# A change to a kernel

A Trainium2 kernel in Tile. Each change is traced through the code before it is run; then its result is given, and at the end why.

## The inputs

From the reference program:

~~~python
D_MODEL = 1024
BATCH = 1
SEQ = 256
DEPTH = 1
DEC_BATCH = 1
DEC_SEQ = 4096
PAST_LEN = 512
GRID_W = 64
CHUNK = 128
ROWS_PER_CHUNK = CHUNK // GRID_W
D_MIX = D_MODEL
D_A = D_MIX // 2
D_B = D_MIX - D_A
HEAD_A = 64
H_A = D_A // HEAD_A
H_B = 8
HEAD_B = D_B // H_B
LORA_W = 64
LORA_A = 64
D_IN = 3 * D_A + D_A + 2 * LORA_W + 2 * LORA_A + 3 * D_B
NORM_EPS = 1e-6
GN_EPS = 6.4e-4
DECAY_OFFSET = 0.5
L2_EPS = 1e-12
kernel_name = 'bidir_rwkv7_chunk_gmlp_hybrid_step'
_drawn_inputs = setup_inputs
def setup_inputs(seed: int = 0) -> dict:
    key = jax.random.key(seed)
    ks = jax.random.split(key, 32)
    f32 = jnp.float32
    nrm = lambda k, shape, s: s * jax.random.normal(k, shape, f32)
    st_shape = (DEC_BATCH, DEPTH, H_A, HEAD_A, HEAD_A)
    return {
        'x_prompt': nrm(ks[0], (BATCH, SEQ, D_MODEL), 1.0),
        'x_sample': nrm(ks[1], (DEC_BATCH, DEC_SEQ, D_MODEL), 1.0),
        'c': nrm(ks[2], (DEC_BATCH, D_MODEL), 1.0),
        'state_fwd': nrm(ks[3], st_shape, 1.0),
        'state_bwd': nrm(ks[4], st_shape, 1.0),
        'c_ctx': nrm(ks[5], (D_MODEL,), 1.0),
        'ln_pre': 1.0 + nrm(ks[6], (DEPTH, D_MODEL), 0.05),
        'ln_post': 1.0 + nrm(ks[7], (DEPTH, D_MODEL), 0.05),
        'w_mod': nrm(ks[8], (DEPTH, D_MODEL, 3 * D_MODEL), 0.5 * D_MODEL ** -0.5),
        'b_mod': nrm(ks[9], (DEPTH, 3 * D_MODEL), 0.02),
        'w_in': nrm(ks[10], (DEPTH, D_MODEL, D_IN), D_MODEL ** -0.5),
        'ts_mu': 0.25 + nrm(ks[11], (DEPTH, 2, 3 * D_A), 0.1),
        'w0': nrm(ks[12], (DEPTH, 2, D_A), 0.5),
        'w_up': nrm(ks[13], (DEPTH, 2, LORA_W, D_A), 0.5 * LORA_W ** -0.5),
        'a0': nrm(ks[14], (DEPTH, 2, D_A), 0.2),
        'a_up': nrm(ks[15], (DEPTH, 2, LORA_A, D_A), 0.5 * LORA_A ** -0.5),
        'k_k': 0.85 + nrm(ks[16], (DEPTH, 2, D_A), 0.05),
        'k_a': 1.0 + nrm(ks[17], (DEPTH, 2, D_A), 0.05),
        'r_k': nrm(ks[18], (DEPTH, 2, H_A, HEAD_A), 0.1),
        'gn_w': 1.0 + nrm(ks[19], (DEPTH, D_A), 0.05),
        'gn_b': nrm(ks[20], (DEPTH, D_A), 0.02),
        'sgu_ln_g': 1.0 + nrm(ks[21], (DEPTH, D_B), 0.05),
        'sgu_ln_b': nrm(ks[22], (DEPTH, D_B), 0.02),
        'w_s': nrm(ks[23], (DEPTH, H_B, CHUNK, CHUNK), CHUNK ** -0.5),
        'b_s': 1.0 + nrm(ks[24], (DEPTH, H_B, CHUNK), 0.1),
        'w_out': nrm(ks[25], (DEPTH, D_MIX, D_MODEL), D_MIX ** -0.5),
    }
def setup_inputs(seed=0):
    import zlib
    import numpy as np
    out = dict(_drawn_inputs(seed))
    spreads = {}
    factors = {'state_fwd': 8.0,
     'state_bwd': 8.0,
     'ln_post': 3.847,
     'gn_w': 7.265,
     'gn_b': 40.31,
     'sgu_ln_g': 6.514,
     'sgu_ln_b': 36.21,
     'b_s': 3.208,
     'r_k': 3.412}
    for name, (base, spread) in spreads.items():
        noise = np.random.default_rng([zlib.crc32(name.encode()), seed]).standard_normal(out[name].shape)
        drawn = base * np.exp(spread * noise) if base else spread * noise
        out[name] = __import__('jax').numpy.asarray(drawn.astype(out[name].dtype))
    for name, factor in factors.items():
        out[name] = (out[name] * factor).astype(out[name].dtype)
    return out
~~~

## The kernel

This version passes the check below. Parts that the changes do not touch are left out, as marked.

~~~python
import math
from contextlib import ExitStack
import concourse.bass as bass
import concourse.tile as tile
from concourse import mybir
F32 = mybir.dt.float32
BF = mybir.dt.bfloat16
F32R = mybir.dt.float32r
AF = mybir.ActivationFunctionType
ALU = mybir.AluOpType
PSUM = bass.MemoryType.PSUM
DRAM = bass.MemoryType.DRAM
DM = 1024
NK = 8
# ... lines 15 to 19 left out
Z_A, WD, U_, VB, Z_B = 1536, 2048, 2304, 2816, 3328
class Mixer:
    def __init__(self, tc, ctx, io, ts_, tp_):
        self.tc, self.nc, self.ctx, self.io = tc, tc.nc, ctx, io
        self.TS, self.TP = ts_, tp_
        self.NT = ts_ + tp_
    def pool(self, ctx, name, bufs=1, space=None):
        kw = {} if space is None else {"space": space}
        return ctx.enter_context(self.tc.tile_pool(name=name, bufs=bufs, **kw))
    def constants(self):
        nc, io = self.nc, self.io
        cp = self.cp = self.pool(self.ctx, "const")
        self.dp = self.pool(self.ctx, "dram", space=DRAM)
        self.wA = self.pool(self.ctx, "wA", bufs=16)
# ... lines 34 to 40 stand in the diff
        self.d_zs = d.tile([NT, 512], F32, name="d_zs")
        self.d_mb = d.tile([512, NT], F32, name="d_mb")
        self.d_yf = d.tile([NT, 512], F32, name="d_yf")
        self.d_bf = d.tile([NT, 8], F32, name="d_bf")
        self.ones = cp.tile([128, 128], F32, name="ones")
        nc.vector.memset(self.ones, 1.0)
        self.ident = cp.tile([128, 128], F32, name="ident")
        nc.gpsimd.affine_select(
            self.ident, self.ones, pattern=[[-1, 128]], compare_op=ALU.is_equal,
            fill=0.0, base=0, channel_multiplier=1,
        )
        self.vT = cp.tile([128, 112], F32, name="vT")
# ... lines 53 to 70 stand in the diff
                nc.sync.dma_start(rows[at : at + n, :], src)
                at += n
            load(io["c"].rearrange("b (k p) -> (b k) p", p=128), 8)
# ... lines 74 to 83 left out
            assert at == 112
            pt = pp.tile([128, 512], F32, name="pt")
            nc.tensor.transpose(pt[:, :112], rows, self.ident[:112, :112])
# ... lines 87 to 121 stand in the diff
        out += [(self.TS + t, m, 1) for t in range(0, self.TP, m)]
        return out
    def xrows(self, t, n):
        if t < self.TS:
            return self.io["x_sample"][0, t : t + n, :]
        return self.io["x_prompt"][0, t - self.TS : t - self.TS + n, :]
    def rsqrt(self, out, x, eps):
# ... lines 129 to 221 stand in the diff
                        for d in range(2):
                            nc.sync.dma_start(
                                self.d_lora[2 * i + d, 0:64, t0 : t0 + n], o[64 * d : 64 * d + 64, :n]
# ... lines 225 to 292 stand in the diff
            for half in range(2):
                ps = pp.tile([128, 512], F32, name="tr", tag="tr")
                for g4 in range(4):
                    nc.tensor.transpose(ps[:, 128 * g4 : 128 * g4 + 128], wsn[:, 4 * half + g4, :], self.ident)
                nc.vector.tensor_copy(wsT[:, 4 * half : 4 * half + 4, :].rearrange("p a b -> p (a b)"), ps)
            gh = st.tile([128, 4], F32, name="gh")
            nc.vector.tensor_scalar_mul(gh, self.vT[:, 104:108], 0.5)
            E = st.tile([128, 4, 128], F32, name="E")
            ps = pp.tile([128, 512], F32, name="tr", tag="tr")
            for g in range(8):
                o = ps[64 * (g % 2) : 64 * (g % 2) + 64, 128 * (g // 2) : 128 * (g // 2) + 128]
# ... lines 304 to 312 stand in the diff
                    for nm in ("v", "z"):
                        ps = acc[nm] = pp.tile([128, 512], F32, name="acc", tag="acc", bufs=4)
                        for k in range(NK):
# ... lines 316 to 322 stand in the diff
                    th = op.tile([128, 512], F32, name="th", tag="th")
                    nc.scalar.activation(th, z, AF.Tanh, scale=0.5)
                    nc.vector.scalar_tensor_tensor(th, th, 1.0, z, op0=ALU.add, op1=ALU.mult)
                    nc.sync.dma_start(self.d_zs[t0 + 128 * i : t0 + 128 * i + 128, :], th)
                    s6 = self.stat.tile([128, 6], F32, name="s6", tag="s6")
                    mv = self.stat.tile([128, 2], F32, name="mv", tag="mv")
# ... lines 329 to 332 left out
                    nc.vector.scalar_tensor_tensor(
                        rb[:, 1:2], mv[:, 0:1], -1.0, rb[:, 0:1], op0=ALU.mult, op1=ALU.mult
                    )
                    vn = op.tile([128, 512], F32, name="vn", tag="vn")
                    nc.scalar.activation(vn, v, AF.Identity, bias=rb[:, 1:2], scale=rb[:, 0:1])
                    ms = pp.tile([128, 512], F32, name="mix", tag="mix")
                    for g in range(8):
                        nc.tensor.matmul(
# ... lines 341 to 359 stand in the diff
        self.dq = self.pool(ctx, f"dq{d}", bufs=3, space=DRAM)
        self.wup = st.tile([65, 2, 512], F32, name="wup")
        for i, (w, b) in enumerate((("w_up", "w0"), ("a_up", "a0"))):
            nc.sync.dma_start(self.wup[0:64, i, :], io[w][0, d])
            nc.sync.dma_start(self.wup[64:65, i, :], io[b][0, d : d + 1, :])
        self.mask = st.tile([128, 2, 2, 64], F32, name="mask")
        sg = 1 if d == 0 else -1
        for pi in range(2):
            for sl in range(2):
                for half in range(2):
                    nc.gpsimd.affine_select(
                        self.mask[64 * half : 64 * half + 64, pi, sl, :], self.ones[64 * half : 64 * half + 64, 0:64],
                        pattern=[[sg, 64]], compare_op=ALU.is_ge, fill=0.0,
                        base=0 if sl == pi else -1, channel_multiplier=-sg,
# ... lines 374 to 387 left out
        rk = self.vT[:, 72 + 4 * d : 76 + 4 * d]
        for hh in range(2):
# ... lines 390 to 411 left out
        for hh in range(2):
# ... lines 413 to 416 left out
        ps = self.px.tile([128, 512], F32, name="us", tag="us")
# ... lines 418 to 420 left out
    def store_state(self, dst):
        nc = self.nc
        ps = self.px.tile([128, 512], F32, name="us", tag="us")
# ... lines 424 to 427 left out
        for hh in range(2):
            nc.sync.dma_start(
                dst.rearrange("(p h) v k -> h v p k", h=2)[hh],
                t[64 * hh : 64 * hh + 64, :, 64 * hh : 64 * hh + 64],
            )
    def prep(self, t0, pp):
        nc, d = self.nc, self.d
# ... lines 435 to 450 stand in the diff
            ps = pp.tile([128, 512], F32, name="prep", tag="prep")
            for p in range(4):
                nc.tensor.matmul(
# ... lines 454 to 456 left out
            pz.append(ps.rearrange("p (a b) -> p a b", a=4))
        on = 1 if d == 0 else 0
        ex = 1 - on
        inc8 = lambda t, o: t.rearrange("p (a c) s -> p a c s", c=2)[:, :, :, o : o + 64]
        nc.scalar.activation(inc8(self.inc, on), c4(pz[0]), AF.Tanh, scale=0.5)
        th = s1.tile([128, 4, 128], F32, name="tha", tag="tha")
        nc.scalar.activation(fl(th), fl(pz[1]), AF.Tanh, scale=0.5)
# ... lines 464 to 471 left out
        gc = s2.tile([128, 4, 2], F32, name="gc", tag="gc", bufs=3)
        e = 64 if d == 0 else 0
        nc.gpsimd.tensor_copy(gc, G.rearrange("p (a c) s -> p a c s", c=2)[:, :, :, e])
        Z = s2.tile([128, 4, 256], F32, name="Z", tag="Z", bufs=3)
        X = s1.tile([128, 4, 256], F32, name="X", tag="X")
# ... lines 477 to 487 left out
        nc.vector.scalar_tensor_tensor(mid(X), c4(th), 1.0, c4(kn), op0=ALU.add, op1=ALU.mult)
        nc.vector.tensor_mul(out(X), c4(q), inc8(Gi, on))
        nc.gpsimd.tensor_mul(fl(q), fl(q), fl(r))
        AB = s2.tile([128, 2, 8, 128], F32, name="AB", tag="AB", bufs=3)
        dA = self.dq.tile([4, 8, 32, 32], F32, name="dA", tag="dA")
        for pi in range(2):
# ... lines 494 to 510 left out
        pb = pp.tile([128, 512], F32, name="prep", tag="prep")
        for p in range(4):
            nc.tensor.matmul(pb[:, 2 * p : 2 * p + 2], q[:, p, :], self.rkb[:, p, :], start=True, stop=True)
        bo = s2.tile([128, 8], F32, name="bo", tag="bo", bufs=3)
        nc.vector.tensor_copy(bo, pb[:, 0:8])
        Ab = s1.tile([128, 32, 32], F32, name="Ab", tag="Ab")
# ... lines 517 to 523 stand in the diff
        AB, Ab = P["AB"], P["Ab"]
        TP = s1.tile([128, 8, 32], F32, name="TP", tag="TP")
        nc.gpsimd.tensor_copy(TP, self.eye)
        tm = s1.tile([128, 8, 32], F32, name="tm", tag="tm")
        for s in (range(31) if d == 0 else range(31, 0, -1)):
            js = slice(0, s // 4 + 1) if d == 0 else slice(s // 4, 8)
            tt = slice(s + 1, 32) if d == 0 else slice(0, s)
# ... lines 531 to 545 left out
        for pi in range(2):
# ... lines 547 to 556 left out
        for pi in range(2):
            pa = self.px.tile([128, 256], F32, name="pt", tag="pt")
            b = 64 * (1 - pi) + 32 * i1
            c = 64 * (1 - pi) + 32 * i2
            for qd in range(2):
                hs = slice(4 * qd, 4 * qd + 4)
                nc.tensor.matmul(
# ... lines 564 to 566 left out
                    tile_position=(b, 0),
                )
            pav = pa.rearrange("p (a h t) -> p a h t", a=2, h=4)
            for h4 in range(4):
                sl = slice(32 * h4, 32 * h4 + 32)
                nc.vector.transpose(W1[sl, 2 * pi : 2 * pi + 2], pav[sl, :, h4, :])
        pb = self.px.tile([128, 512], F32, name="pt", tag="pt")
        for pi in range(2):
            b = 64 * (1 - pi) + 32 * i1
            for qd in range(2):
                o = pb[b : b + 32, 128 * qd : 128 * qd + 128]
                nc.tensor.matmul(
                    o, W1[:, 2 * pi + qd, :], self.bd[:, 2 * pi + qd].rearrange("p a b -> p (a b)"),
                    start=True, stop=True, tile_position=(0, b),
                )
            nc.scalar.mul(
                Tt[b : b + 32, :, 32 * i2 : 32 * i2 + 32],
                pb[b : b + 32, :256].rearrange("p (a b) -> p a b", a=8), -1.0,
            )
# ... lines 586 to 592 stand in the diff
            for p in range(4):
                nc.tensor.transpose(
# ... lines 595 to 608 stand in the diff
        for i in range(-2, n):
            if i >= 0:
                before(order[i])
                self.scan(order[i], Ps[i], sink)
                tail = after(i, order[i], Ps[i])
            if 0 <= i + 1 < n:
                self.rows(Ps[i + 1], pp)
# ... lines 616 to 621 left out
    def scan(self, t0, P, sink):
        nc, d = self.nc, self.d
        Z, AB, tk, UV, Tt, gc = (P[n] for n in ("Z", "AB", "tk", "UV", "Tt", "gc"))
        S = self.S
        for pi in ((0, 1) if d == 0 else (1, 0)):
# ... lines 627 to 639 left out
            xs = self.s1.tile([128, 512], F32, name="xs", tag="xs")
# ... lines 641 to 649 left out
            for h in range(8):
                p, hh = h % 4, h // 4
# ... lines 652 to 655 left out
            for hh in range(2):
                sl = slice(64 * hh, 64 * hh + 64)
# ... lines 658 to 660 left out
            for h in range(8):
                nc.tensor.matmul(
                    xy[r, hs[h]], AB[:, pi, h, r], UV[:, pi, hs[h]],
                    start=False, stop=True, skip_group_check=True, tile_position=(0, 64 * pi),
                )
            sink(pi, r, xy)
    def phase2(self):
# ... lines 668 to 689 stand in the diff
                        wh, wl = ws[2 * j + b]
# ... lines 691 to 697 stand in the diff
                    nc.sync.dma_start(s, self.d_s[128 * j : 128 * j + 128, t0 : t0 + n])
                    th = op.tile([128, 256], F32, name="th", tag="th")
                    nc.scalar.activation(th, ps[:, 1, :], AF.Tanh, scale=0.5)
                    nc.vector.scalar_tensor_tensor(th, th, 1.0, ps[:, 1, :], op0=ALU.add, op1=ALU.mult)
                    nc.gpsimd.tensor_mul(s, s, th)
# ... lines 703 to 718 left out
    def phase3(self):
        nc, io = self.nc, self.io
        with ExitStack() as ctx:
# ... lines 722 to 729 left out
                    pg = pp.tile([128, 512], F32, name="acc", tag="acc")
# ... lines 731 to 742 left out
            nc.scalar.dma_start(gnb, io["gn_b"].to_broadcast([128, 512]))
            ws = {}
            for q in range(4):
                for half in range(2):
                    src = io["w_out"][0, 256 * q : 256 * q + 256, 512 * half : 512 * half + 512]
                    ws[q, half] = self.split_w(
# ... lines 749 to 760 stand in the diff
            def finish(t0, y, bv):
                s6 = self.stat.tile([128, 8, 6], F32, name="s68", tag="s68")
                mv = self.stat.tile([128, 8, 2], F32, name="mv8", tag="mv8")
# ... lines 764 to 766 left out
                rs = self.stat.tile([128, 8], F32, name="rs8", tag="rs8")
                self.rsqrt(rs, mv[:, :, 1], GN_EPS)
                for h in range(8):
                    sl = slice(64 * h, 64 * h + 64)
# ... lines 771 to 785 left out
                ps = pp.tile([128, 512], F32, name="acc", tag="acc")
# ... lines 787 to 793 left out
                    po = pp.tile([128, 512], F32, name="acc", tag="acc")
# ... lines 795 to 812 left out
                    o = op.tile([128, 512], F32, name="on", tag="zs")
# ... lines 814 to 830 left out
            def after(i, t0, P):
                yt = y[0]
                return lambda: finish(t0, yt, P["bv"])
            order = list(range(self.TS - 128, -1, -128)) + list(range(self.NT - 128, self.TS - 1, -128))
            self.pipeline(order, pp, before, sink, after)
# ... lines 836 to 842 stand in the diff
        if upto >= 2:
            self.phase2()
        if upto >= 3:
            self.phase3()
_INS = [
    "x_prompt", "x_sample", "c", "state_fwd", "state_bwd", "c_ctx", "ln_pre", "ln_post", "w_mod", "b_mod",
# ... lines 849 to 851 left out
def kernel(**inputs):
# ... lines 853 to 856 left out
    arrays, io = {}, {}
    for name in _INS:
        a = _np.ascontiguousarray(inputs[name])
        arrays[f"in_{name}"] = a
        io[name] = nc.dram_tensor(f"in_{name}", a.shape, mybir.dt.from_np(a.dtype), kind="ExternalInput").ap()
    xp, xs = io["x_prompt"].shape, io["x_sample"].shape
    outs = {"y_prompt": xp, "y_sample": xs, "new_state_fwd": (1, 1, 8, 64, 64), "new_state_bwd": (1, 1, 8, 64, 64)}
    for name, shape in outs.items():
        io[name] = nc.dram_tensor(f"out_{name}", shape, F32, kind="ExternalOutput").ap()
# ... lines 866 to 870 left out
~~~

## The check

Each version is built for the chip and then run in the instruction-level simulator with its race detector on. The run must end, and the outputs must be finite and agree with the reference within bounds. A version can fail by a data race, a semaphore race, a deadlock, NaN or inf, wrong values, a read of memory that it has not written, or a refusal by the build. The simulator fills memory that was never written with NaN and refuses most reads of bytes that still belong to an earlier tile. Tile gives a tile its slot at its first write; tiles of one tag take their slots in the order in which the code first writes them, while other ready work may be reordered; a deadlock over slots is found when the kernel is built.

## Change 1, to the kernel above

~~~diff
--- before.py
+++ after.py
@@ -34,7 +34,9 @@
         self.stat = self.pool(self.ctx, "stat", bufs=4)
         NT = self.NT
         d = self.dp
-        self.d_rkv = d.tile([1536, NT], F32, name="d_rkv")
+        self.d_rk = d.tile([1024, NT], F32, name="d_rk")
+        self.d_v = d.tile([NT, 512], F32, name="d_v")
+        self.d_h = d.tile([(NT + 511) // 512, 128, 2 * NK, 512], F32, name="d_h")
         self.d_lora = d.tile([4, 65, NT], F32, name="d_lora")
         self.d_kk = d.tile([2, 512, NT], F32, name="d_kk")
         self.d_s = d.tile([512, NT], F32, name="d_s")
@@ -53,18 +55,16 @@
         self.mod = cp.tile([128, 24, 2], F32, name="mod")
         self.sc = cp.tile([128, 8, 2], F32, name="sc")
         self.gl = cp.tile([128, 8, 2], F32, name="gl")
-        self.rstd = cp.tile([128, NT // 128], F32, name="rstd")
+        self.c0t = cp.tile([128, 12], F32, name="c0t")
         self.mhalf = cp.tile([128, 8], F32, name="mhalf")
         nc.vector.memset(self.mhalf, -0.5)
         self.l2e = cp.tile([128, 1], F32, name="l2e")
         nc.vector.memset(self.l2e, L2_EPS)
-    def phase0(self):
+    def phase0(self, hp, sp):
         nc, io = self.nc, self.io
         with ExitStack() as ctx:
-            sp = self.pool(ctx, "p0", bufs=1)
-            wp = self.pool(ctx, "p0w", bufs=4)
             pp = self.pool(ctx, "p0p", bufs=1, space=PSUM)
-            rows = sp.tile([112, 128], F32, name="rows")
+            rows = sp.tile([112, 128], F32, name="rows", tag="win")
             at = 0
             def load(src, n):
                 nonlocal at
@@ -87,35 +87,66 @@
             nc.vector.tensor_copy(self.vT, pt[:, :112])
             vT = self.vT
             cv = vT[:, 0:16].rearrange("p (b k) -> p k b", b=2)
-            th = sp.tile([128, 8, 2], F32, name="th")
+            th = self.stat.tile([128, 8, 2], F32, name="th", tag="th0")
             nc.scalar.activation(th, cv, AF.Tanh, scale=0.5)
-            sc2 = sp.tile([128, 8, 2], F32, name="sc2")
+            sc2 = self.cp.tile([128, 8, 2], F32, name="sc2")
             nc.vector.scalar_tensor_tensor(sc2, th, 1.0, cv, op0=ALU.add, op1=ALU.mult)
+            self.sc2 = sc2
             pm = pp.tile([128, 512], F32, name="pm")
-            pmv = pm[:, :48].rearrange("p (c b) -> p c b", b=2)
-            for lo, hi, nm in ((0, 16, "a"), (16, 24, "b")):
-                w = (hi - lo) * 128
-                for k in range(NK):
-                    wt = wp.tile([128, 2048], F32, name=f"wm{nm}{k}", tag="wm")
-                    nc.sync.dma_start(
-                        wt[:, :w], io["w_mod"][0, 128 * k : 128 * k + 128, 128 * lo : 128 * hi]
+            wts = [hp.tile([128, 2, 2048], F32, name=f"wm{k}", tag="h") for k in range(NK // 2)]
+            for k in range(NK):
+                wt = wts[k // 2][:, k % 2]
+                (nc.sync if k % 2 == 0 else nc.scalar).dma_start(wt, io["w_mod"][0, 128 * k : 128 * k + 128, 0:2048])
+                for g in range(4):
+                    nc.tensor.matmul(
+                        pm[32 * g : 32 * g + 2, :], sc2[:, k, :], wt[:, 512 * g : 512 * g + 512],
+                        start=(k == 0), stop=(k == NK - 1), tile_position=(0, 32 * g), skip_group_check=True,
                     )
-                    for ct in range(lo, hi):
-                        nc.tensor.matmul(
-                            pmv[:, ct, :], wt[:, 128 * (ct - lo) : 128 * (ct - lo) + 128], sc2[:, k, :],
-                            start=(k == 0 and ct == 0), stop=(k == NK - 1), skip_group_check=True,
-                        )
-                bm = vT[:, 32 + lo : 32 + hi].unsqueeze(2).to_broadcast([128, hi - lo, 2])
+            mr = sp.tile([128, 512], F32, name="mr", tag="win")
+            nc.gpsimd.memset(mr, 0.0)
+            for g in range(4):
+                nc.vector.tensor_copy(mr[32 * g : 32 * g + 2, :], pm[32 * g : 32 * g + 2, :])
+            pt = pp.tile([128, 512], F32, name="pt2")
+            for j in range(4):
+                nc.tensor.transpose(pt[:, 128 * j : 128 * j + 128], mr[:, 128 * j : 128 * j + 128], self.ident)
+            ptv = pt.rearrange("p (j c) -> p j c", j=4)
+            for g in range(4):
+                bm = vT[:, 32 + 4 * g : 36 + 4 * g].unsqueeze(2).to_broadcast([128, 4, 2])
                 nc.vector.scalar_tensor_tensor(
-                    self.mod[:, lo:hi, :], pmv[:, lo:hi, :], 0.5, bm, op0=ALU.mult, op1=ALU.add
-                )
-                if lo == 0:
-                    lp = vT[:, 16:24].unsqueeze(2).to_broadcast([128, 8, 2])
-                    nc.vector.scalar_tensor_tensor(
-                        self.sc, self.mod[:, 8:16, :], 1.0, lp, op0=ALU.add, op1=ALU.mult
-                    )
-            lq = vT[:, 24:32].unsqueeze(2).to_broadcast([128, 8, 2])
-            nc.vector.tensor_mul(self.gl, self.mod[:, 16:24, :], lq)
+                    self.mod[:, 4 * g : 4 * g + 4, :], ptv[:, :, 32 * g : 32 * g + 2], 0.5, bm,
+                    op0=ALU.mult, op1=ALU.add,
+                )
+            lp = vT[:, 16:24].unsqueeze(2).to_broadcast([128, 8, 2])
+            nc.vector.scalar_tensor_tensor(
+                self.sc, self.mod[:, 8:16, :], 1.0, lp, op0=ALU.add, op1=ALU.mult
+            )
+    def gate(self, pool, pp, ptag):
+        nc, io, vT = self.nc, self.io, self.vT
+        pm = pp.tile([128, 512], F32, name="pm", tag=ptag)
+        for k in range(NK):
+            wt = pool.tile([128, 1024], F32, name="wg", tag="wst")
+            nc.scalar.dma_start(wt, io["w_mod"][0, 128 * k : 128 * k + 128, 2048:3072])
+            for g in range(2):
+                nc.tensor.matmul(
+                    pm[32 * g : 32 * g + 2, :], self.sc2[:, k, :], wt[:, 512 * g : 512 * g + 512],
+                    start=(k == 0), stop=(k == NK - 1), tile_position=(0, 32 * g), skip_group_check=True,
+                )
+        mr = pool.tile([64, 512], F32, name="mrg", tag="vn")
+        nc.gpsimd.memset(mr, 0.0)
+        for g in range(2):
+            nc.vector.tensor_copy(mr[32 * g : 32 * g + 2, :], pm[32 * g : 32 * g + 2, :])
+        pt = pp.tile([128, 512], F32, name="ptg", tag=ptag)
+        for j in range(4):
+            nc.tensor.transpose(pt[:, 64 * j : 64 * j + 64], mr[:, 128 * j : 128 * j + 128], self.ident[:64, :64])
+        ptv = pt[:, 0:256].rearrange("p (j c) -> p j c", j=4)
+        for g in range(2):
+            bm = vT[:, 48 + 4 * g : 52 + 4 * g].unsqueeze(2).to_broadcast([128, 4, 2])
+            nc.vector.scalar_tensor_tensor(
+                self.mod[:, 16 + 4 * g : 20 + 4 * g, :], ptv[:, :, 32 * g : 32 * g + 2], 0.5, bm,
+                op0=ALU.mult, op1=ALU.add,
+            )
+        lq = vT[:, 24:32].unsqueeze(2).to_broadcast([128, 8, 2])
+        nc.vector.tensor_mul(self.gl, self.mod[:, 16:24, :], lq)
     def blocks(self, n):
         out = [(t, n, 0) for t in range(0, self.TS, n)]
         m = min(n, self.TP)
@@ -129,93 +160,135 @@
         nc = self.nc
         nc.gpsimd.tensor_scalar_add(out, x, eps)
         nc.gpsimd.tensor_tensor(out, out, self.mhalf[:, : out.shape[-1]], op=ALU.pow)
-    def norm_rows(self, xp, t, stats=False):
+    def norm_rows(self, xp, t0, n):
         nc = self.nc
-        x = xp.tile([128, DM], F32, name="x", tag="x")
-        nc.sync.dma_start(x, self.xrows(t, 128))
-        rs = self.rstd[:, t // 128 : t // 128 + 1]
-        if stats:
+        xs = []
+        for t in range(t0, t0 + n, 128):
+            x = xp.tile([128, DM], F32, name="x", tag="x")
+            nc.sync.dma_start(x, self.xrows(t, 128))
+            rs = self.stat.tile([128, 1], F32, name="rstd", tag="rstd")
             junk = xp.tile([128, DM], BF, name="xj", tag="xj", bufs=1)
             ss = self.stat.tile([128, 1], F32, name="ss", tag="ss")
             nc.scalar.activation(junk, x, AF.Square, scale=1.0 / 32.0, accum_out=ss)
             self.rsqrt(rs, ss, EPS)
-        nc.vector.tensor_scalar_mul(x, x, rs)
-        return x
-    def make_h(self, xp, hp, pp, ptag, t0, n, who, stats=False):
+            nc.vector.tensor_scalar_mul(x, x, rs)
+            xs.append(x)
+        return xs
+    def make_h(self, xs, xp, hp, pp, blk, n, who):
         nc = self.nc
-        xs = [self.norm_rows(xp, t0 + 128 * i, stats) for i in range(n // 128)]
-        hi, lo = [], []
+        hi = hp.tile([128, NK, 512], F32R, name="hh", tag="h")
+        lo = hp.tile([128, NK, 512], F32R, name="hl", tag="h")
         for k in range(NK):
-            ps = pp.tile([128, 512], F32, name=ptag, tag=ptag)
+            ps = pp.tile([128, 512], F32, name="tr", tag="tr")
             for i, x in enumerate(xs):
                 nc.tensor.transpose(ps[:, 128 * i : 128 * i + 128], x[:, 128 * k : 128 * k + 128], self.ident)
             s, b = self.sc[:, k, who : who + 1], self.mod[:, k, who : who + 1]
-            h = hp.tile([128, n], F32R, name="hh", tag="h")
-            l = hp.tile([128, n], F32R, name="hl", tag="h")
-            t = xp.tile([128, n], F32, name="ht", tag="ht", bufs=2)
-            nc.vector.tensor_scalar(t, ps[:, :n], s, b, op0=ALU.mult, op1=ALU.add)
-            nc.scalar.copy(h, t)
-            nc.gpsimd.tensor_sub(l, t, h.bitcast(F32))
-            hi.append(h)
-            lo.append(l)
+            t = xp.tile([128, 512], F32, name="ht", tag="ht", bufs=2)
+            nc.vector.tensor_scalar(t[:, :n], ps[:, :n], s, b, op0=ALU.mult, op1=ALU.add)
+            nc.scalar.copy(hi[:, k, :n], t[:, :n])
+            nc.gpsimd.tensor_sub(lo[:, k, :n], t[:, :n], hi[:, k, :n].bitcast(F32))
+            if k % 4 == 3:
+                for w, h in enumerate((hi, lo)):
+                    nc.sync.dma_start(
+                        self.d_h[blk, :, NK * w + k - 3 : NK * w + k + 1, :n], h[:, k - 3 : k + 1, :n].bitcast(F32)
+                    )
         return hi, lo
+    def load_h(self, hp, blk, c0, n):
+        nc = self.nc
+        out = []
+        for w in range(2):
+            h = hp.tile([128, NK, n], F32R, name="hld", tag="h")
+            nc.sync.dma_start(h.bitcast(F32), self.d_h[blk, :, NK * w : NK * w + NK, c0 : c0 + n])
+            out.append(h)
+        return out
     def split_w(self, pool, stage, tag, src, shape, stag="h"):
         nc = self.nc
         hi = pool.tile(shape, F32R, name=f"{tag}h", tag=tag)
         lo = pool.tile(shape, F32R, name=f"{tag}l", tag=tag)
-        m = shape[1] // 2
-        for q in range(2):
-            st = stage.tile([128, m, shape[2]], F32, name="wst", tag=stag)
-            nc.sync.dma_start(st, src[:, m * q : m * q + m, :])
-            h, l = hi[:, m * q : m * q + m, :], lo[:, m * q : m * q + m, :]
-            nc.scalar.copy(h, st)
-            nc.vector.tensor_sub(l, st, h.bitcast(F32))
+        st = stage.tile(shape, F32, name="wst", tag=stag)
+        nc.sync.dma_start(st, src)
+        nc.scalar.copy(hi, st)
+        nc.vector.tensor_sub(lo, st, hi.bitcast(F32))
         return hi, lo
+    def shift(self, op, ps, carry, ct, n, first, last, o):
+        nc = self.nc
+        w = op.tile([128, 514], F32, name="win", tag="win")
+        nc.scalar.copy(w[:, 2 : 2 + n], ps[:, :n])
+        if first:
+            nc.gpsimd.memset(w[:, 0:2], 0.0)
+        else:
+            nc.gpsimd.tensor_copy(w[:, 0:2], carry[:, ct, :])
+        if not last:
+            nc.gpsimd.tensor_copy(carry[:, ct, :], w[:, n : n + 2])
+        m0, m1, mc = (t[:, ct : ct + 1] for t in (self.vT[:, 80:92], self.vT[:, 92:104], self.c0t))
+        e = n + 1 if last else n
+        nc.gpsimd.tensor_scalar_mul(o[:, :e], w[:, :e], m0)
+        nc.vector.scalar_tensor_tensor(o[:, :e], w[:, 1 : 1 + e], mc, o[:, :e], op0=ALU.mult, op1=ALU.add)
+        nc.vector.scalar_tensor_tensor(o[:, :n], w[:, 2 : 2 + n], m1, o[:, :n], op0=ALU.mult, op1=ALU.add)
+        return (1 if first else 0), e
+    def project(self, ps, w, hi, lo, n):
+        wh, wl = w
+        for k in range(NK):
+            for j, (a, b) in enumerate(((wh, hi), (wh, lo), (wl, hi))):
+                self.nc.tensor.matmul(
+                    ps[:, :n], a[:, k, :], b[:, k, :n],
+                    start=(k == 0 and j == 0), stop=(k == NK - 1 and j == 2),
+                )
     def phase1a(self):
         nc, io = self.nc, self.io
         w_in = io["w_in"][0]
         with ExitStack() as ctx:
-            wB = self.pool(ctx, "wB", bufs=12)
             xp = self.pool(ctx, "x1a", bufs=4)
-            hp = self.pool(ctx, "h1a", bufs=24)
+            hp = self.pool(ctx, "h1a", bufs=4)
             op = self.pool(ctx, "o1a", bufs=2)
             st = self.pool(ctx, "st1a", bufs=1)
+            blocks = self.blocks(512)
+            xs = self.norm_rows(xp, *blocks[0][:2])
+            self.phase0(hp, op)
             pp = self.pool(ctx, "p1a", bufs=2, space=PSUM)
-            cols = [WD, WD + 128] + [128 * j for j in range(12)]
+            cols = [WD, WD + 128] + [128 * j for j in range(8)]
             ws = []
+            wB = self.pool(ctx, "wB", bufs=4)
             for i, c0 in enumerate(cols):
                 pool, tag = (self.wA, "wA") if i < 8 else (wB, "wB")
                 src = w_in[:, c0 : c0 + 128].rearrange("(k p) c -> p k c", p=128)
-                ws.append(self.split_w(pool, hp, tag, src, [128, NK, 128]))
+                ws.append(self.split_w(pool, op, tag, src, [128, NK, 128], "wst"))
             one = self.ones[0:4].unsqueeze(1).to_broadcast([4, self.NT // 128, 128])
             nc.scalar.dma_start(self.d_lora[:, 64, :].rearrange("a (b c) -> a b c", c=128), one)
-            carry = st.tile([128, 12, 2], F32, name="carry")
-            c0t = st.tile([128, 12], F32, name="c0t")
-            mu0, mu1 = self.vT[:, 80:92], self.vT[:, 92:104]
-            nc.vector.tensor_add(c0t, mu0, mu1)
-            nc.vector.tensor_scalar(c0t, c0t, -1.0, 1.0, op0=ALU.mult, op1=ALU.add)
-            blk = st.tile([128, 128], F32, name="blk")
-            nc.vector.memset(blk, 0.0)
-            nc.vector.memset(blk[0:64, 0:64], 1.0)
-            nc.vector.memset(blk[64:128, 64:128], 1.0)
+            carry = st.tile([128, 8, 2], F32, name="carry")
+            nc.vector.tensor_add(self.c0t, self.vT[:, 80:92], self.vT[:, 92:104])
+            nc.vector.tensor_scalar(self.c0t, self.c0t, -1.0, 1.0, op0=ALU.mult, op1=ALU.add)
             kk2 = st.tile([128, 8], F32, name="kk2")
             nc.vector.tensor_mul(kk2, self.vT[:, 56:64], self.vT[:, 56:64])
-            wn = st.tile([128, 8, 128], F32, name="wn")
-            for i in range(8):
-                nc.vector.tensor_scalar_mul(wn[:, i, :], blk, kk2[:, i : i + 1])
-            for t0, n, who in self.blocks(512):
-                hi, lo = self.make_h(xp, hp, pp, "tr", t0, n, who, stats=True)
+            wn = st.tile([128, 4, 72], F32, name="wn")
+            nc.vector.memset(wn, 0.0)
+            for d in range(2):
+                for p in range(4):
+                    for hh in range(2):
+                        sl, c = slice(64 * hh, 64 * hh + 64), 64 * d + 2 * p + hh
+                        nc.vector.tensor_copy(wn[sl, p, c : c + 1], kk2[sl, 4 * d + p : 4 * d + p + 1])
+            sel = st.tile([128, 4, 2, 64], F32R, name="sel")
+            selp = op.tile([128, 8, 64], F32, name="selp", tag="kn")
+            for q in range(4):
+                r = slice(32 * q, 32 * q + 32)
+                nc.gpsimd.affine_select(
+                    selp[r], self.ones[r, 0:1].unsqueeze(2).to_broadcast([32, 8, 64]),
+                    pattern=[[-1, 8], [0, 64]], compare_op=ALU.is_equal, fill=0.0,
+                    base=0, channel_multiplier=1,
+                )
+            nc.vector.tensor_copy(sel.rearrange("p a b c -> p (a b c)"), selp.rearrange("p a b -> p (a b)"))
+            rn = st.tile([128, 514], F32R, name="rn")
+            nc.gpsimd.memset(rn.bitcast(F32), 0.0)
+            for bi, (t0, n, who) in enumerate(blocks):
+                if bi:
+                    xs = self.norm_rows(xp, t0, n)
+                hi, lo = self.make_h(xs, xp, hp, pp, bi, n, who)
                 first = t0 in (0, self.TS)
                 last = t0 + n in (self.TS, self.NT)
-                for i, c0 in enumerate(cols):
-                    wh, wl = ws[i]
+                ks = []
+                for i in range(10):
                     ps = pp.tile([128, 512], F32, name="acc", tag="acc", bufs=4)
-                    for k in range(NK):
-                        for j, (a, b) in enumerate(((wh, hi), (wh, lo), (wl, hi))):
-                            nc.tensor.matmul(
-                                ps[:, :n], a[:, k, :], b[k],
-                                start=(k == 0 and j == 0), stop=(k == NK - 1 and j == 2),
-                            )
+                    self.project(ps, ws[i], hi, lo, n)
                     if i < 2:
                         o = op.tile([128, 513], F32, name="lo", tag="sh")
                         nc.scalar.activation(o[:, :n], ps[:, :n], AF.Copy)
@@ -225,68 +298,79 @@
                             )
                         continue
                     ct = i - 2
-                    w = op.tile([128, 514], F32, name="win", tag="win")
-                    nc.scalar.copy(w[:, 2 : 2 + n], ps[:, :n])
-                    if first:
-                        nc.gpsimd.memset(w[:, 0:2], 0.0)
+                    if ct >= 4:
+                        o = op.tile([128, 513], F32, name="shk", tag="shk", bufs=4)
                     else:
-                        nc.gpsimd.tensor_copy(w[:, 0:2], carry[:, ct, :])
-                    if not last:
-                        nc.gpsimd.tensor_copy(carry[:, ct, :], w[:, n : n + 2])
-                    m0, m1, mc = mu0[:, ct : ct + 1], mu1[:, ct : ct + 1], c0t[:, ct : ct + 1]
-                    o = op.tile([128, 513], F32, name="sh", tag="sh")
-                    e = n + 1 if last else n
-                    nc.gpsimd.tensor_scalar_mul(o[:, :e], w[:, :e], m0)
-                    nc.vector.scalar_tensor_tensor(
-                        o[:, :e], w[:, 1 : 1 + e], mc, o[:, :e], op0=ALU.mult, op1=ALU.add
+                        o = op.tile([128, 513], F32, name="sh", tag="sh")
+                    a, e = self.shift(op, ps, carry, ct, n, first, last, o)
+                    nc.sync.dma_start(
+                        self.d_rk[128 * ct : 128 * ct + 128, t0 - 1 + a : t0 - 1 + e], o[:, a:e]
                     )
-                    nc.vector.scalar_tensor_tensor(
-                        o[:, :n], w[:, 2 : 2 + n], m1, o[:, :n], op0=ALU.mult, op1=ALU.add
-                    )
-                    a = 1 if first else 0
-                    nc.sync.dma_start(
-                        self.d_rkv[128 * ct : 128 * ct + 128, t0 - 1 + a : t0 - 1 + e], o[:, a:e]
-                    )
-                    if not 4 <= ct < 8:
+                    if ct < 4:
                         continue
                     p = ct - 4
-                    sq = op.tile([128, 513], F32, name="sq", tag="sq", bufs=1)
+                    ks.append(o)
+                    cuts = [(a, min(e, 512))] + ([(511, 513)] if e > 512 else [])
+                    sq = op.tile([128, 513], F32, name="sq", tag="sh")
                     nc.scalar.activation(sq[:, :e], o[:, :e], AF.Square)
+                    if p == 0:
+                        pss = [pp.tile([128, 512], F32, name="nrm", tag="nrm") for _ in cuts]
+                    for (c, f), ps in zip(cuts, pss):
+                        nc.tensor.matmul(ps[:72, : f - c], wn[:, p, :], sq[:, c:f], start=(p == 0), stop=(p == 3))
+                    if p < 3:
+                        continue
+                    rf = op.tile([72, 513], F32, name="rf", tag="kn")
+                    for (c, f), ps in zip(cuts, pss):
+                        nc.scalar.activation(rf[:, c:f], ps[:72, : f - c], AF.Sqrt, bias=self.l2e[:72])
+                    nc.vector.reciprocal(rf[:, a:e], rf[:, a:e])
                     for d in range(2):
-                        kn = op.tile([128, 513], F32, name="kn", tag="kn")
-                        for c in range(a, e, 512):
-                            f = min(e, c + 512)
-                            pn = pp.tile([128, 512], F32, name="nrm", tag="nrm")
-                            nc.tensor.matmul(
-                                pn[:, : f - c], wn[:, 4 * d + p, :], sq[:, c:f], start=True, stop=True
+                        r = slice(64 * d, 64 * d + 8)
+                        nc.scalar.copy(rn[r, a:e], rf[r, a:e])
+                        nc.vector.tensor_sub(rn[64 * d + 32 : 64 * d + 40, a:e], rf[r, a:e], rn[r, a:e].bitcast(F32))
+                    for p in range(4):
+                        for d in range(2):
+                            o = ks[p]
+                            kn = op.tile([128, 513], F32, name="kn", tag="kn") if d == 0 else o
+                            kc = self.vT[:, 56 + 4 * d + p : 57 + 4 * d + p]
+                            for c, f in cuts:
+                                b = 512 if f > 512 else c
+                                pn = pp.tile([128, 512], F32, name="nrm", tag="nrm")
+                                g0 = c - (f - c) % 2
+                                nc.tensor.matmul(
+                                    pn[:, : f - g0], sel[64 * d : 64 * d + 64, p].rearrange("p a b -> p (a b)"),
+                                    rn[64 * d : 64 * d + 64, g0:f], start=True, stop=True,
+                                )
+                                nc.vector.scalar_tensor_tensor(
+                                    kn[:, b:f], o[:, b:f], kc, pn[:, b - g0 : f - g0], op0=ALU.mult, op1=ALU.mult
+                                )
+                            nc.sync.dma_start(
+                                self.d_kk[d, 128 * p : 128 * p + 128, t0 - 1 + a : t0 - 1 + e], kn[:, a:e]
                             )
-                            nc.scalar.activation(kn[:, c:f], pn[:, : f - c], AF.Sqrt, bias=self.l2e)
-                        nc.vector.reciprocal(kn[:, a:e], kn[:, a:e])
-                        kc = self.vT[:, 56 + 4 * d + p : 57 + 4 * d + p]
-                        nc.vector.scalar_tensor_tensor(
-                            kn[:, a:e], o[:, a:e], kc, kn[:, a:e], op0=ALU.mult, op1=ALU.mult
-                        )
-                        nc.sync.dma_start(
-                            self.d_kk[d, 128 * p : 128 * p + 128, t0 - 1 + a : t0 - 1 + e], kn[:, a:e]
-                        )
     def phase1b(self):
         nc, io = self.nc, self.io
         w_in = io["w_in"][0]
         with ExitStack() as ctx:
-            xp = self.pool(ctx, "x1b", bufs=4)
-            hp = self.pool(ctx, "h1b", bufs=24)
+            hp = self.pool(ctx, "h1b", bufs=4)
+            wz = self.pool(ctx, "wz", bufs=8)
             op = self.pool(ctx, "o1b", bufs=2)
             st = self.pool(ctx, "st1b", bufs=1)
             pp = self.pool(ctx, "p1b", bufs=2, space=PSUM)
             ws = {}
+            wv = []
+            for ct in range(4):
+                src = w_in[:, 1024 + 128 * ct : 1152 + 128 * ct].rearrange("(k p) c -> p k c", p=128)
+                wv.append(self.split_w(self.wA, op, "wA", src, [128, NK, 128], "wst"))
             for nm, c0 in (("v", VB), ("z", Z_A)):
                 for q in range(4):
+                    pool, tag = (self.wA, "wA") if nm == "v" else (wz, "wz")
                     src = w_in[256 * q : 256 * q + 256, c0 : c0 + 512].rearrange("(k p) c -> p k c", p=128)
-                    ws[nm, q] = self.split_w(self.wA, hp, "wA", src, [128, 2, 512])
-            wsn = st.tile([128, 8, 128], F32, name="wsn")
+                    ws[nm, q] = self.split_w(pool, op, tag, src, [128, 2, 512], "wst")
+            carry = st.tile([128, 12, 2], F32, name="carry")
+            self.gate(op, pp, "mix")
+            wsn = op.tile([128, 8, 128], F32, name="wsn", tag="wst")
             nc.scalar.dma_start(wsn, io["w_s"][0].rearrange("g p q -> p g q"))
             wsT = st.tile([128, 8, 128], F32, name="wsT")
-            bb = st.tile([128, 512], F32, name="bb")
+            bb = op.tile([128, 512], F32, name="bb", tag="th")
             nc.scalar.dma_start(bb, io["sgu_ln_b"].to_broadcast([128, 512]))
             bs = st.tile([1, 8, 128], F32, name="bs")
             nc.scalar.dma_start(bs, io["b_s"])
@@ -304,9 +388,25 @@
                 nc.tensor.matmul(o, bb[:, 64 * g : 64 * g + 64], wsT[:, g, :], start=True, stop=False)
                 nc.tensor.matmul(o, self.ones[0:1, :64], bs[:, g, :], start=False, stop=True)
             nc.scalar.mul(E.rearrange("p a b -> p (a b)"), ps, 0.5)
-            for t0, n, who in self.blocks(512):
-                hi, lo = self.make_h(xp, hp, pp, "tr", t0, n, who)
-                sT = op.tile([128, 4, 512], F32, name="sT", tag="sT")
+            for bi, (t0, n, who) in enumerate(self.blocks(512)):
+                hi, lo = self.load_h(hp, bi, 0, n)
+                first = t0 in (0, self.TS)
+                last = t0 + n in (self.TS, self.NT)
+                vs = []
+                for ct in range(4):
+                    ps = pp.tile([128, 512], F32, name="acc", tag="acc", bufs=4)
+                    self.project(ps, wv[ct], hi, lo, n)
+                    o = op.tile([128, 513], F32, name="shv", tag="shv", bufs=4)
+                    a, e = self.shift(op, ps, carry, 8 + ct, n, first, last, o)
+                    vs.append(o)
+                for c in range(a, e, 128):
+                    f = min(e, c + 128)
+                    ps = pp.tile([128, 512], F32, name="tr", tag="tr")
+                    for ct in range(4):
+                        nc.tensor.transpose(ps[: f - c, 128 * ct : 128 * ct + 128], vs[ct][:, c:f], self.ident)
+                    vr = op.tile([128, 512], F32, name="vr", tag="th")
+                    nc.scalar.copy(vr[: f - c], ps[: f - c])
+                    nc.sync.dma_start(self.d_v[t0 - 1 + c : t0 - 1 + f, :], vr[: f - c])
                 for i in range(n // 128):
                     sub = slice(128 * i, 128 * i + 128)
                     acc = {}
@@ -316,7 +416,7 @@
                             wh, wl = ws[nm, k // 2]
                             for j, (a, b) in enumerate(((hi, wh), (hi, wl), (lo, wh))):
                                 nc.tensor.matmul(
-                                    ps, a[k][:, sub], b[:, k % 2, :],
+                                    ps, a[:, k, sub], b[:, k % 2, :],
                                     start=(k == 0 and j == 0), stop=(k == NK - 1 and j == 2),
                                 )
                     z, v = acc["z"], acc["v"]
@@ -341,19 +441,19 @@
                             ms[64 * (g % 2) : 64 * (g % 2) + 64, 128 * (g // 2) : 128 * (g // 2) + 128],
                             vn[:, 64 * g : 64 * g + 64], wsT[:, g, :], start=True, stop=True,
                         )
+                    sT = op.tile([128, 4, 128], F32, name="sT", tag="sT")
                     for j in range(4):
                         nc.vector.scalar_tensor_tensor(
-                            sT[:, j, sub], ms[:, 128 * j : 128 * j + 128], gh[:, j : j + 1], E[:, j, :],
+                            sT[:, j, :], ms[:, 128 * j : 128 * j + 128], gh[:, j : j + 1], E[:, j, :],
                             op0=ALU.mult, op1=ALU.add,
                         )
-                nc.sync.dma_start(
-                    self.d_s[:, t0 : t0 + n].rearrange("(j p) t -> p j t", p=128), sT[:, :, :n]
-                )
+                    tt = slice(t0 + 128 * i, t0 + 128 * i + 128)
+                    nc.sync.dma_start(self.d_s[:, tt].rearrange("(j p) t -> p j t", p=128), sT)
     def scan_setup(self, ctx, d):
         nc, io = self.nc, self.io
         self.d = d
         st = self.pool(ctx, f"st{d}")
-        self.kp = self.pool(ctx, f"kp{d}", bufs=6)
+        self.kp = self.pool(ctx, f"kp{d}", bufs=5)
         self.s1 = self.pool(ctx, f"s1{d}", bufs=1)
         self.s2 = self.pool(ctx, f"s2{d}", bufs=2)
         self.px = self.pool(ctx, f"px{d}", bufs=1, space=PSUM)
@@ -435,16 +535,15 @@
         s1, s2 = self.s1, self.s2
         fl = lambda t: t.rearrange("p a b -> p (a b)")
         c4 = lambda t: t.rearrange("p a (c s) -> p a c s", c=2)
-        r, k, v, kn = (self.kp.tile([128, 4, 128], F32, name=n, tag="rk") for n in ("r", "k", "v", "kn"))
+        r, k, kn = (self.kp.tile([128, 4, 128], F32, name=n, tag="rk") for n in ("r", "k", "kn"))
         lw = s2.tile([65, 2, 128], F32, name="lw", tag="lw")
         nc.sync.dma_start(
             lw, self.d_lora[:, :, t0 : t0 + 128].rearrange("(a d) r t -> d r a t", d=2)[d]
         )
         rows = lambda a: a[:, t0 : t0 + 128].rearrange("(j p) t -> p j t", p=128)
-        nc.sync.dma_start(k, rows(self.d_rkv[512:1024]))
+        nc.sync.dma_start(k, rows(self.d_rk[512:1024]))
         nc.sync.dma_start(kn, rows(self.d_kk[d]))
-        nc.sync.dma_start(r, rows(self.d_rkv[0:512]))
-        nc.sync.dma_start(v, rows(self.d_rkv[1024:1536]))
+        nc.sync.dma_start(r, rows(self.d_rk[0:512]))
         nc.scalar.activation(lw[0:64, 0, :], lw[0:64, 0, :], AF.Tanh)
         pz = []
         for i in range(2):
@@ -517,7 +616,7 @@
         nc.sync.dma_start(
             fl(Ab), dA.rearrange("g h s t -> (g h) (s t)").unsqueeze(0).to_broadcast([4, 32, 1024])
         )
-        return dict(Z=Z, X=X, AB=AB, Ab=Ab, gc=gc, bo=bo, v=v, t0=t0)
+        return dict(Z=Z, X=X, AB=AB, Ab=Ab, gc=gc, bo=bo, t0=t0)
     def invert(self, P, pp):
         nc, d, s1 = self.nc, self.d, self.s1
         fl = lambda t: t.rearrange("p a b -> p (a b)")
@@ -586,7 +685,7 @@
         P["Tt"] = Tt
     def rows(self, P, pp):
         nc, s2 = self.nc, self.s2
-        X, v = P["X"], P["v"]
+        X, t0 = P["X"], P["t0"]
         tk = s2.tile([128, 2, 512], F32, name="tk", tag="tk")
         for pi in range(2):
             ps = self.px.tile([128, 512], F32, name="pt", tag="pt")
@@ -595,14 +694,11 @@
                     ps[:, 128 * p : 128 * p + 128], X[:, p, 128 * pi : 128 * pi + 128], self.ident
                 )
             nc.scalar.copy(tk[:, pi, :], ps)
-        pv = self.px.tile([128, 512], F32, name="pt", tag="pt")
-        for p in range(4):
-            nc.tensor.transpose(pv[:, 128 * p : 128 * p + 128], v[:, p, :], self.ident)
         UV = s2.tile([128, 2, 512], F32, name="UV", tag="UV")
         for pi in range(2):
             sl = slice(64 * pi, 64 * pi + 64)
-            nc.scalar.copy(UV[sl, pi, :], pv[sl])
-        P.update(tk=tk, UV=UV, bv=self.bonus(P["t0"], P["bo"], pv))
+            nc.sync.dma_start(UV[sl, pi, :], self.d_v[t0 + 64 * pi : t0 + 64 * pi + 64, :])
+        P.update(tk=tk, UV=UV, bv=self.bonus(t0, P["bo"]))
     def pipeline(self, order, pp, before, sink, after):
         n = len(order)
         Ps = [None] * (n + 2)
@@ -668,22 +764,21 @@
         nc, io = self.nc, self.io
         w_in = io["w_in"][0]
         with ExitStack() as ctx:
-            xp = self.pool(ctx, "x2", bufs=2)
-            hp = self.pool(ctx, "h2", bufs=16)
+            hp = self.pool(ctx, "h2", bufs=3)
             op = self.pool(ctx, "o2", bufs=2)
             pp = self.pool(ctx, "p2", bufs=2, space=PSUM)
             self.scan_setup(ctx, 0)
-            def bonus(t0, bo, pv):
+            def bonus(t0, bo):
                 nc.sync.dma_start(self.d_bf[t0 : t0 + 128, :], bo)
             self.bonus = bonus
             ws = []
             for j in range(4):
                 for c0 in (U_, Z_B):
                     src = w_in[:, c0 + 128 * j : c0 + 128 * j + 128].rearrange("(k p) c -> p k c", p=128)
-                    ws.append(self.split_w(self.wA, xp, "wA", src, [128, NK, 128], "x"))
+                    ws.append(self.split_w(self.wA, hp, "wA", src, [128, NK, 128], "h"))
             def proj(t0, who):
                 n = 256
-                hi, lo = self.make_h(xp, hp, pp, "acc", t0, n, who)
+                hi, lo = self.load_h(hp, t0 // 512, t0 % 512, n)
                 for j in range(4):
                     ps = pp.tile([128, 2, 256], F32, name="acc", tag="acc")
                     for b in range(2):
@@ -691,7 +786,7 @@
                         for k in range(NK):
                             for i, (x, y) in enumerate(((wh, hi), (wh, lo), (wl, hi))):
                                 nc.tensor.matmul(
-                                    ps[:, b, :], x[:, k, :], y[k],
+                                    ps[:, b, :], x[:, k, :], y[:, k, :],
                                     start=(k == 0 and i == 0), stop=(k == NK - 1 and i == 2),
                                 )
                     s = op.tile([128, 256], F32, name="s", tag="s")
@@ -749,12 +844,13 @@
                         self.wA, o2, "wA", src.rearrange("(k p) c -> p k c", p=128), [128, 2, 512], "mb"
                     )
             h8 = lambda t: t.rearrange("p (h c) -> p h c", h=8)
-            def bonus(t0, bo, pv):
+            def bonus(t0, bo):
                 bf = self.s2.tile([128, 8], F32, name="bf", tag="bf")
                 nc.sync.dma_start(bf, self.d_bf[t0 : t0 + 128, :])
                 nc.gpsimd.tensor_add(bf, bf, bo)
                 bv = self.s2.tile([128, 512], F32, name="bv", tag="bv")
-                nc.vector.tensor_mul(h8(bv), h8(pv), bf.unsqueeze(2).to_broadcast([128, 8, 64]))
+                nc.sync.dma_start(bv, self.d_v[t0 : t0 + 128, :])
+                nc.vector.tensor_mul(h8(bv), h8(bv), bf.unsqueeze(2).to_broadcast([128, 8, 64]))
                 nc.gpsimd.tensor_add(bv, bv, gnb)
                 return bv
             self.bonus = bonus
@@ -836,7 +932,6 @@
             self.store_state(io["new_state_bwd"][0, 0])
     def run(self, upto=9):
         self.constants()
-        self.phase0()
         if upto >= 1:
             self.phase1a()
             self.phase1b()
~~~

### Trace

**Step 1. The hunks.**
- constants: `d_rkv` becomes `d_rk` [1024,NT], `d_v` [NT,512] and `d_h` [9,128,16,512]. `rstd` is dropped and `c0t` moves to the const pool.
- phase0: takes pools `hp` and `op`. `sc2` is now the stationary operand, writing 2 partitions per quadrant of `pm`. New `mr` and `pt2`.
- gate: new, for `mod[:,16:24]` and `gl`, with tags wst, vn, mix.
- norm_rows and make_h: one F32R `hi` and `lo` [128,8,512] per block, stored to `d_h`. New `load_h`.
- split_w: one staging tile. New helpers `shift` and `project`.
- phase1a: 10 column tiles. New `wn` [128,4,72], `sel`, `selp`, `rn`, `rf`, `cuts`.
- phase1b: new `wv`, pool `wz`, gate call, `bb` on tag th, v transposed into `d_v`, `sT` per 128 tokens.
- scan_setup and prep: `kp` has 5 bufs, `v` is dropped.
- rows, bonus: read `d_v`.
- phase2: `load_h`, `h2` has 3 bufs.
- run: the `phase0()` call is removed.

**Step 2. phase0 and gate.** Can one group's start clear another's bits? Group g writes `pm[32g:32g+2]`. The Trainium skill, PSUM — Partial Sum Buffer, states that a first matmul clears bits only in the quadrants it writes, so the four groups are independent. `mr` is memset before its copies, so the transposes read written bytes. `ptv[p,j,32g+b]` holds column 512g+128j+p, which is tile 4g+j and matches `mod[:,4g:4g+4]` and `vT[:,32+4g:36+4g]`. In gate the offset is 16+4g with bias columns 48+4g. Tag h has four `wm` tiles in 4 slots, released after the k loop. Tag win has `rows` and `mr` in 2 slots.

**Step 3. Space in phase1a, per partition.**
- wA 16×4 = 64 KiB, wB 16, h1a 4×16 = 64.
- x 16, xj 2, ht 4.
- win about 4.1, wst 8, sh 4.1, shk 8.1, kn 4.1.
- st: `wn` 1152 B, `sel` 2048, `rn` 2056, small tiles, about 5.3 KiB.
- const about 1.9 KiB, stat about 2.4 KiB with some tags unprinted.

The sum is about 204 KiB against about 208. In bytes, large tiles give 174×1024 = 178176 for wA, wB, h, x, xj, ht and wst. The ten 513/514-wide slots at 2080 give 20800. st is about 5376, const about 2000 and stat about 2400. The total is about 208750, below about 212,800. PSUM holds tr 2 + acc 4 + nrm 2 = 8 banks, opened after p0p closes.

**Step 4. Space in phase1b and phase2.** Phase1b: wA 64, h 64, wz 32, wst 8, vn 4, th 4, win 4, shv 8, sT 4, `wsT` 4, `bs` 4, `E` 2, giving about 202.5 KiB. With const and stat it is about 206.5 KiB. In bytes: 190×1024 = 194560, plus six slots at 2080 = 12480, plus `carry` and `gh` 128, plus about 4400, gives about 211600 against about 212,800. Lines 316 to 332 are partly left out, so the total is not firm. Phase2 grows from 16+8+2 to 24 KiB of h tiles, so it does not grow.

**Step 5. Slots in the k-norm.** The four `shk` tiles are live until the p loop and have 4 bufs. In the last sample block n=512, a=0, e=513, so `cuts` = [(0,512),(511,513)] and `pss` takes both nrm slots. They are released after the Sqrt reads, and only then is `pn` written. `rf` shares tag kn with `selp` and `kn`, and is released after the `rn` writes. No cycle forms.

**Step 6. Indices of the norm.** `wn[sl,p,64d+2p+hh]` puts head 2p+hh of direction d on row 64d+2p+hh. Other rows give sqrt(1e-12), whose reciprocal 1e6 is finite. `selp[r]` is 1 where local channel equals j, repeated per quadrant, so `sel[64d:64d+64,p]` picks rows 64d+2p+hh (hi) and 64d+32+2p+hh (lo). All other `rn` rows are zero from the memset.
- First block: a=1, f=512, g0 = 1−1 = 0. `rn[:,0]` is zero and the width 512 is even.
- Prompt block: (1,257), width 256, g0=1.
- Last sample block with d=1, `kn` is `o`: the first cut writes 0:512. The second has b=512, writes 512:513 and reads `pn[:,1:2]`. No column is scaled twice.

**Step 7. Operands of the lo write.** `nc.vector.tensor_sub(rn[64*d+32:64*d+40], rf[r], rn[r])` has both inputs starting at partition 64d, with only the output 32 further on. The refusal for differing start partitions concerns inputs, so this line does not trigger it.

**Step 8. `d_v` in the first block.** a=1, e=512 gives c = 1,129,257,385, with the last piece 127 wide, writing rows 0..510. A middle block writes t0−1..t0+510. The last sample block adds c=512, f=513, one row, 4095. The prompt block writes rows 4096..4351. All rows are written before phase2 reads them. `carry[:,8+ct]` is written in the first block before it is read. `a` is rebound by the inner matmul loop only after these uses.

**Step 9. `bb` on tag th.** The tile is loaded and read by the E matmuls before the block loop, then `vr` and `th` rotate through two slots. `wsn` on wst follows gate's `wg` tiles and is released after its transposes. `gl` is now written in phase1b. Its reader lines are left out, and lie in phase3 by their position.

**Step 10. `d_h` coverage.** Block 8 is written `:256`. Phase2 reads `t0//512`=8, column 0, n=256, and phase1b reads the same range. Stores at k=3 and k=7 cover slots 0..15. Tag h in phase2 has 3 slots for hi, lo and the next hi, and the weight staging finishes first.

**Step 11. F32R producers.** Who writes each F32R matmul operand? In make_h, `nc.scalar.copy(hi...)` and `tensor_sub(lo...)` write the F32R type, so the value is rounded on write. `load_h` instead writes `h.bitcast(F32)` by `nc.sync.dma_start`, and `project` reads the tile as F32R. The Trainium skill, DMA: Bandwidth & Descriptors, says a float32r destination always casts and needs the GpSimd queue, so the bitcast makes the DMA itself legal. The matmul then consumes an F32R operand whose last writer had an F32 output. The memset `rn.bitcast(F32)` does the same for the zero rows. By contrast `sel` is built in F32 `selp` and copied into F32R by an engine, a route needed only if an F32-typed writer is not accepted. The data itself was already rounded. The Trainium skill does not say whether the build checks the producer's type, so this stays open as a possible refusal.

**Step 12. Forecast.** No printed line gives a certain race, stale read, slot cycle or index error. The open points are both at build time: the F32-typed writes into F32R operands in `load_h` and `rn`, and the margin of under 2 KiB in phase1b. The riskiest new access is the in-place `kn = o` over two cuts, closed by `b = 512 if f > 512 else c`. A pass is forecast, with a build refusal as the likeliest alternative.

Verdict before the run: it passes the check (chance of passing: 57 in 100).

### Result

The version passed the check. It also gave the right result on a Trainium2 chip.

## Why change 1 passed

A near version deadlocked:

~~~text
DeadlockException: Deadlock detected!
Tile hld_5908 (needed by I-5909, InstDMACopy from kernel.py::201) is waiting for a slot of tag 'h' of pool 'h1b' (bufs=4); all of that tag's slots are held by hld_4940, hld_4942, hld_5424, hld_5426.
Tile wst_4844 (needed by I-4845, InstDMACopy from kernel.py::209) is waiting for a slot of tag 'wst' (without tag= or offset=, a tile's tag is its name) of pool 'o1b' (bufs=2); all of that tag's slots are held by wst_4832, wst_4838.
Tile wz0l_4831 (needed by I-4835, InstTensorTensor from kernel.py::211) is waiting for a slot of tag 'wz0' of pool 'st1b' (bufs=1); all of that tag's slots are held by wz0h_4830.
[cut]
~~~

From that version to this one (the hunks that bear on the fault; 3 others are left out):

~~~diff
--- before.py
+++ after.py
@@ -351,4 +352,5 @@
         with ExitStack() as ctx:
             hp = self.pool(ctx, "h1b", bufs=4)
+            wz = self.pool(ctx, "wz", bufs=8)
             op = self.pool(ctx, "o1b", bufs=2)
             st = self.pool(ctx, "st1b", bufs=1)
@@ -361,13 +363,13 @@
             for nm, c0 in (("v", VB), ("z", Z_A)):
                 for q in range(4):
-                    pool, tag = (self.wA, "wA") if nm == "v" else (st, f"wz{q}")
+                    pool, tag = (self.wA, "wA") if nm == "v" else (wz, "wz")
                     src = w_in[256 * q : 256 * q + 256, c0 : c0 + 512].rearrange("(k p) c -> p k c", p=128)
                     ws[nm, q] = self.split_w(pool, op, tag, src, [128, 2, 512], "wst")
             carry = st.tile([128, 12, 2], F32, name="carry")
             self.gate(op, pp, "mix")
-            wsn = st.tile([128, 8, 128], F32, name="wsn")
+            wsn = op.tile([128, 8, 128], F32, name="wsn", tag="wst")
             nc.scalar.dma_start(wsn, io["w_s"][0].rearrange("g p q -> p g q"))
             wsT = st.tile([128, 8, 128], F32, name="wsT")
-            bb = st.tile([128, 512], F32, name="bb")
+            bb = op.tile([128, 512], F32, name="bb", tag="th")
             nc.scalar.dma_start(bb, io["sgu_ln_b"].to_broadcast([128, 512]))
             bs = st.tile([1, 8, 128], F32, name="bs")
~~~

The tightest place is the slot count for the split weights in `phase1b`. `split_w` makes `hi` and `lo` under one `tag`, and both stay live through the block loop, so each call needs two slots. The code sets this count, and the message shows what a short count does.

The original kernel held the v and z weights in `wA`: 8 calls, 16 tiles, `bufs=16`. The four new `wv` calls take 8 of those slots and the `VB` weights take the other 8. The z weights now go to `self.pool(ctx, "wz", bufs=8)`: 4 calls, 8 tiles, 8 slots.

The near version used `(st, f"wz{q}")`, with `st1b` at `bufs=1`. `wz0h_4830` holds the only slot until the last z matmul. Each z accumulation group also needs `wl`, which is `wz0l_4831`, waiting for that same slot.

The other two message lines likely follow from this. The blocked `tensor_sub` keeps its `wst` staging tile, and the `hld` tiles wait on z matmuls that never run. Tile found the cycle while building, so that version gave no program.

Moving `wsn` and `bb` onto tags `wst` and `th` frees 6 KiB per partition, likely to make room for the 32 KiB of `wz`; no version with the `wz` pool but without that move is shown.

The trace in hindsight. The forecast was right. It missed the decisive count: step 4 used "wz 32" only as space, and no step matched `split_w`'s two tiles per call against `wz` (8 of 8) or `wA` (16 of 16) in `phase1b`. Steps 5, 6, 8 and 10 carried the pass on norm slots, indices and DRAM coverage. 

The build and the chip run settle both open doubts. The `bitcast(F32)` writes into F32R operands from step 11 are accepted, and `phase1b` fits, at about 211600 of about 212,800 bytes by step 4's estimate. Steps 3 and 4 estimated the const and stat pools with lines left out. Step 9 guessed where `gl` is read.

To carry over. When a change moves weights to another pool or tag, count the tiles the helper creates per call under that tag (here `hi` and `lo`) that stay live through the loop. Compare that total with the tag's `bufs`.
